# A change to a kernel

A Trainium2 kernel in Tile. Each change is traced through the code before it is run; then its result is given, and at the end why.

## The inputs

From the reference program:

~~~python
D_MODEL = 2048
BATCH = 1
SEQ = 256
DEPTH = 1
PLE_DIM = 256
BLK = 128
EPS = 1e-6
A_HEAD_DIM = 128
A_WIDTH = D_MODEL // 2
A_HEADS = A_WIDTH // A_HEAD_DIM
A_BRANCHES = ((128, 1), (512, 4), (2048, 16))
B_HEAD_DIM = 64
B_WIDTH = D_MODEL - A_WIDTH
B_HEADS = B_WIDTH // B_HEAD_DIM
B_GROUP = 8
B_KV_HEADS = B_HEADS // B_GROUP
B_WINDOW = 128
MIX_WIDTH = A_WIDTH + B_WIDTH
IN_COLS = 3 * A_WIDTH + B_WIDTH + 2 * B_KV_HEADS * B_HEAD_DIM
N_GROUPS = 4
EXPERTS_PER_GROUP = 8
N_EXPERTS = N_GROUPS * EXPERTS_PER_GROUP
TOP_K = 2
D_EXPERT = D_MODEL // 8
kernel_name = "hymba_dilated_sinkswa_hiermoe_ple"
_drawn_inputs = setup_inputs
def setup_inputs(seed: int = 0) -> dict:
    key = jax.random.key(seed)
    ks = jax.random.split(key, 20)
    def nrm(k, shape, scale):
        return jax.random.normal(k, shape, jnp.float32) * scale
    return {
        "x": nrm(ks[0], (BATCH, SEQ, D_MODEL), 1.0),
        "p": nrm(ks[1], (DEPTH, BATCH, SEQ, PLE_DIM), 1.0),
        "w_in": nrm(ks[2], (DEPTH, D_MODEL, IN_COLS), D_MODEL ** -0.5),
        "w_out": nrm(ks[3], (DEPTH, MIX_WIDTH, D_MODEL), MIX_WIDTH ** -0.5),
        "sinks": nrm(ks[4], (DEPTH, B_HEADS), 1.0),
        "g_mix": 1.0 + nrm(ks[5], (DEPTH, D_MODEL), 0.02),
        "g_moe": 1.0 + nrm(ks[6], (DEPTH, D_MODEL), 0.02),
        "g_ple": 1.0 + nrm(ks[7], (DEPTH, D_MODEL), 0.02),
        "g_final": 1.0 + nrm(ks[8], (D_MODEL,), 0.02),
        "w_grp": nrm(ks[9], (DEPTH, D_MODEL, N_GROUPS), D_MODEL ** -0.5),
        "b_grp": nrm(ks[10], (DEPTH, N_GROUPS), 0.01),
        "w_exp": nrm(ks[11], (DEPTH, D_MODEL, N_GROUPS, EXPERTS_PER_GROUP), D_MODEL ** -0.5),
        "b_exp": nrm(ks[12], (DEPTH, N_GROUPS, EXPERTS_PER_GROUP), 0.01),
        "w_gate": nrm(ks[13], (DEPTH, N_EXPERTS, D_MODEL, D_EXPERT), D_MODEL ** -0.5),
        "w_up": nrm(ks[14], (DEPTH, N_EXPERTS, D_MODEL, D_EXPERT), D_MODEL ** -0.5),
        "w_down": nrm(ks[15], (DEPTH, N_EXPERTS, D_EXPERT, D_MODEL), D_EXPERT ** -0.5),
        "w_ple": nrm(ks[16], (DEPTH, PLE_DIM, D_MODEL), PLE_DIM ** -0.5),
        "w_ple_gate": nrm(ks[17], (DEPTH, D_MODEL, D_MODEL), D_MODEL ** -0.5),
    }
def setup_inputs(seed=0):
    import zlib
    import numpy as np
    out = dict(_drawn_inputs(seed))
    spreads = {}
    factors = {'g_ple': 39.959, 'g_final': 8.194, 'b_grp': 5.384, 'b_exp': 4.703}
    for name, (base, spread) in spreads.items():
        noise = np.random.default_rng([zlib.crc32(name.encode()), seed]).standard_normal(out[name].shape)
        drawn = base * np.exp(spread * noise) if base else spread * noise
        out[name] = __import__('jax').numpy.asarray(drawn.astype(out[name].dtype))
    for name, factor in factors.items():
        out[name] = (out[name] * factor).astype(out[name].dtype)
    return out
~~~

## The kernel

This version passes the check below. Parts that the changes do not touch are left out, as marked.

~~~python
import math
import numpy as np
import concourse.bass as bass
import concourse.tile as tile
from concourse import bacc, bass_utils, mybir
from concourse._compat import with_exitstack
from concourse.masks import make_identity
F32 = mybir.dt.float32
F32R = mybir.dt.float32r
BF16 = mybir.dt.bfloat16
I32 = mybir.dt.int32
U32 = mybir.dt.uint32
AF = mybir.ActivationFunctionType
ALU = mybir.AluOpType
AX = mybir.AxisListType
PSUM = bass.MemoryType.PSUM
P = 128
S = 256
D = 2048
NT = 2
NC = D // P
IN_COLS = 4352
AH = 8
BH = 16
BP = BH // 2
NG = 4
EPG = 8
NE = NG * EPG
GW = 8
NL = GW + NE
DE = 256
CAP = 32
PLE = 256
EPS = 1e-6
BIG = 1.0e30
DELAYS = ((0, 0, 4, 5, 6), (0, 1, 2, 3, 4))
ROWS = (4, 5, 6, 7)
CUT = (2, 4, 6, 8)
BANKS = (0, 3), (1, 1)
UNITS = (((0, 1), (2, 3), (4, 5), (6, 7)), ((2, 3), (6, 7), (0, 1), (4, 5)))
W4 = 2
ON_V = (3, 7)
CUT_G = (6, 7)
LOOK = 4
SECOND = (0, 1)
BLOCKS = ((0, 512), (512, 512), (1024, 512), (1536, 256), (1792, 256))
CHUNK = [b // P for b, _ in BLOCKS]
WARM = (1, 1)
START = (6, 8)
PACE = ((0,) + (2,) * 7, (0,) + (2,) * 7, (2, 4, 4, 4), (4, 3, 1, 0))
QA, KA, VA, QB, KB = 0, 1024, 2048, 3072, 4096
class Ring:
    def __init__(self, nc):
        self.nc, self.slots, self.turn = nc, [], 0
    def grow(self, pool, n):
        self.slots += [[self.turn + 0.5, pool] for _ in range(n)]
    def tile(self, shape, name, dtype=F32, keep=False):
        self.turn += 1
        slot = min(self.slots, key=lambda s: s[0])
        slot[0] = math.inf if keep else self.turn
        self.last = slot
        return slot[1].tile(shape, dtype, name=name, tag="w")
    def load(self, view, shape, name):
        w = self.tile(shape, name)
        self.nc.sync.dma_start(w, view)
        return w
@with_exitstack
def layer(ctx, tc, T, out):
    nc = tc.nc
    V, A, G, PE = nc.vector, nc.scalar, nc.gpsimd, nc.tensor
# ... lines 71 to 73 left out
    const = ctx.enter_context(tc.tile_pool(name="const", bufs=1))
    ident = const.tile([P, P], F32, name="ident")
    ones = const.tile([P, P], F32, name="ones")
    eps = const.tile([P, 1], F32, name="eps")
    iota0 = const.tile([P, NE], F32, name="iota0")
    iota1 = const.tile([P, NE], F32, name="iota1")
    ones_b = const.tile([P, P], BF16, name="ones_b")
    triu_b = const.tile([P, P], BF16, name="triu_b")
    gmoe = const.tile([P, NC], F32, name="gmoe")
    gmoe_r = const.tile([P, NC], F32, name="gmoe_r")
    wcomb = const.tile([P, NT, NE], F32, name="wcomb")
    rank = const.tile([P, NT, NE], F32, name="rank")
    rstd1 = const.tile([P, NT], F32, name="rstd1")
    cnt_i = const.tile([P, 1], I32, name="cnt_i")
    sel = const.tile([P, P], F32, name="sel")
    brt = const.tile([P, NL], F32, name="brt")
    ss4 = const.tile([P, NT, 4], F32, name="ss4")
    hpool = ctx.enter_context(tc.tile_pool(name="hpool", bufs=1))
    h = hpool.tile([P, NT, D], F32, name="h")
    h_flat = h.rearrange("p t d -> p (t d)")
    ring1 = ctx.enter_context(tc.tile_pool(name="ring1", bufs=3))
    ring = Ring(nc)
    ring.grow(ring1, 3)
    pool_mix = tc.tile_pool(name="mix", bufs=1, reuse_waits="tile")
    mix = pool_mix.__enter__()
    mix_hi = mix.tile([P, NC, S], F32R, name="mix_hi")
    mix_lo = mix.tile([P, NC, S], F32R, name="mix_lo")
    gmix = mix.tile([P, NC], F32, name="gmix")
    sink = mix.tile([P, BH], F32, name="sink")
    nsink = mix.tile([P, BH], F32, name="nsink")
    wr = mix.tile([P, NC * NL + 96 - NL], F32, name="wr")
    wr_v = wr[:, 0 : NC * NL].rearrange("p (b c n) -> p b c n", b=4, c=4)
    def rows4(v):
        return v.rearrange("(b p c) -> p b c", b=4, c=4)
# ... lines 108 to 111 left out
    first = [ring.tile([P, 2, 4, 512], "w") for _ in range(2)]
    def load_x(b):
        cs = slice(b * 512, (b + 1) * 512)
        for t in range(NT):
            nc.sync.dma_start(h[:, t, cs], x[t * P : (t + 1) * P, cs])
# ... lines 117 to 126 left out
    def router_setup():
# ... lines 128 to 133 left out
        triu = qkv.tile([P, P], F32, name="triu", tag="bias", bufs=4)
# ... lines 135 to 145 left out
    pool_split = tc.tile_pool(name="split", bufs=4, reuse_waits="tile")
    split = pool_split.__enter__()
    pool_qkv = tc.tile_pool(name="qkv", bufs=1, reuse_waits="tile")
    qkv = pool_qkv.__enter__()
    pool_xn = tc.tile_pool(name="xn", bufs=1, side="right", reuse_waits="tile")
    xn = pool_xn.__enter__()
    xn_hi = xn.tile([P, NC, S], F32R, name="xn_hi")
    xn_lo = xn.tile([P, NC, S], F32R, name="xn_lo")
    pool_mm = tc.tile_pool(name="ps_mm", bufs=2, space=PSUM, reuse_waits="tile")
    ps_mm = pool_mm.__enter__()
    pool_at = tc.tile_pool(name="ps_at", bufs=1, space=PSUM, reuse_waits="tile")
    ps_at = pool_at.__enter__()
    dist = qkv.tile([P, 2 * P], F32, name="dist")
    nlc_a = qkv.tile([P, 2 * P], F32, name="nlc_a")
    nlc_b = qkv.tile([P, 2 * P], F32, name="nlc_b")
    def distance_tables():
        di = qkv.tile([P, 2 * P], I32, name="di", tag="bias", bufs=4)
        m4 = qkv.tile([P, 2 * P], I32, name="m4", tag="bias", bufs=4)
        cc = qkv.tile([P, 2 * P], F32, name="cc", tag="bias", bufs=4)
        tmp = qkv.tile([P, 2 * P], F32, name="tmp", tag="bias", bufs=4)
# ... lines 166 to 171 left out
        for mask in (3, 15):
            V.tensor_scalar(m4, di, mask, None, ALU.bitwise_and)
            V.tensor_scalar(tmp, m4, 0.0, None, ALU.is_equal)
            V.tensor_tensor(cc, cc, tmp, ALU.add)
        V.tensor_scalar(nlc_a, cc, 2.0, -math.log(2.0), ALU.is_equal, ALU.mult)
        V.tensor_scalar(tmp, cc, 3.0, -math.log(3.0), ALU.is_equal, ALU.mult)
        V.tensor_tensor(nlc_a, nlc_a, tmp, ALU.add)
        V.tensor_scalar(tmp, cc, 0.0, BIG, ALU.is_equal, ALU.mult)
        V.tensor_tensor(nlc_a, nlc_a, tmp, ALU.add)
        G.affine_select(nlc_a, nlc_a, [[-1, 2 * P]], ALU.is_ge, BIG, base=P, channel_multiplier=1)
    ssq = mix.tile([P, NT, 4], F32, name="ssq")
    rstd0 = mix.tile([P, NT], F32, name="rstd0")
    rb = qkv.tile([P, S], F32, name="rb")
    def x_block(b):
        h_v = h[:, :, b * 512 : (b + 1) * 512].rearrange("p t (q c) -> p t c q", c=4)
        for c in range(0, 4, 2):
            tp = ps_at.tile([P, 2, S], F32, name="tp", tag="S", bufs=2)
# ... lines 189 to 191 left out
            for k in range(2):
                n = 4 * b + c + k
                A.activation(xn_hi[:, n, :], tp[:, k, :], AF.Copy, scale=gmix[:, n : n + 1])
            for k in range(2):
                n = 4 * b + c + k
# ... lines 197 to 199 left out
    def x_squares(b):
        for t in range(NT):
            jk = qkv.tile([P, 512], F32, name="jk", tag="tt", bufs=2)
            hb = h[:, t, b * 512 : (b + 1) * 512]
            if t:
                V.tensor_tensor_reduce(jk, hb, hb, 1.0, 0.0, ALU.mult, ALU.add, ssq[:, t, b : b + 1])
            else:
                A.activation(jk, hb, AF.Square, accum_out=ssq[:, t, b : b + 1])
    def input_factor():
        V.tensor_reduce(rstd0, ssq, AX.X, ALU.add)
        A.activation(rstd0, rstd0, AF.Sqrt, bias=eps, scale=1.0 / D)
        V.reciprocal(rstd0, rstd0)
    def input_factor_rows():
        tp = ps_at.tile([P, 2, S], F32, name="tp", tag="S", bufs=2)
        for t in range(NT):
            rc = qkv.tile([P, P], F32, name="rc", tag="bias", bufs=4)
            V.tensor_scalar(rc, ones, rstd0[:, t : t + 1], None, ALU.mult)
            PE.matmul(tp[:, 0, t * P : (t + 1) * P], rc, ident, start=(t == 0), stop=True, skip_group_check=True)
        V.tensor_copy(rb, tp[:, 0, :])
    def split_w(wv, n):
        wh = split.tile([P, 512], F32R, name="wh", tag="wh")
        wl = split.tile([P, 512], F32R, name="wl", tag="wl")
        A.activation(wh[:, :n], wv, AF.Copy)
        V.tensor_tensor(wl[:, :n], wv, wh[:, :n].bitcast(F32), ALU.subtract)
        return wh, wl
# ... lines 225 to 242 left out
    def load_columns(col, n, b0, nb):
        w = ring.tile([P, nb, 4, n], "w")
        for b in range(nb):
            nc.sync.dma_start(w[:, b], w_in_v[:, b0 + b, :, col : col + n])
        return w
    def projection(col, n, token_major, w=None, ahead=()):
        ps = ps_mm.tile([P, 1024], F32, name="ps", tag="mm")
        nb = 2 if n == 512 else 4
        ahead = list(ahead)
        for b0 in range(0, 4, nb):
            w = w if w is not None and b0 == 0 else load_columns(col, n, b0, nb)
            for k in range(4 * nb):
                whl = ahead.pop(0) if ahead else split_w(w[:, k // 4, k % 4, :], n)
                chunk(ps, 4 * b0 + k, whl, n, token_major)
        return ps
    def scaled(dst, ps, scale):
        n = dst.shape[1]
        V.scalar_tensor_tensor(
            dst, ps, scale, rb.unsqueeze(1).to_broadcast([P, n, S]), ALU.mult, ALU.mult
        )
    kpad = qkv.tile([P, 2, 2, S], F32, name="kpad")
    vb = qkv.tile([P, NT, P], F32, name="vb")
    qb = qkv.tile([P, BP, S], F32, name="qb")
    with tc.manual_schedule():
        ps = ps_mm.tile([P, 1024], F32, name="ps", tag="mm")
        def cut(n):
            return split_w(first[n // 8][:, n // 4 % 2, n % 4, :], 512)
        idle = ps_at.tile([P, 512], F32, name="idle", tag="O")
# ... lines 271 to 292 left out
    ps = projection(KB, 256, False, kv_w, ahead)
# ... lines 294 to 296 left out
    vbt = qkv.tile([P, S], F32, name="vbt")
    V.tensor_tensor(vbt, ps[:, S : 2 * S], rb, ALU.mult)
    tp = ps_at.tile([P, 2, S], F32, name="tp", tag="S", bufs=2)
# ... lines 300 to 304 left out
    def head_bias(slope, nlc):
        nb = qkv.tile([P, 2 * P], F32, name="nb", tag="bias", bufs=4)
        G.tensor_scalar(nb, dist, slope, None, ALU.mult)
        G.tensor_tensor(nb, nb, nlc, ALU.add)
        return nb
    def normalise(pr, den, n):
        rec = qkv.tile([P, 4], F32, name="rec", tag="rec", bufs=3)
        V.reciprocal(rec[:, : 2 * n], den[:, : 2 * n])
        for i in range(n):
            V.tensor_scalar(pr[:, i, 0:P], pr[:, i, 0:P], rec[:, 2 * i : 2 * i + 1], None, ALU.mult)
            V.tensor_scalar(pr[:, i, P:384], pr[:, i, P:384], rec[:, 2 * i + 1 : 2 * i + 2], None, ALU.mult)
    def masked_exp(tt, pr, i, s0, s1, nb, first, nm, den):
        V.tensor_tensor_reduce(tt[:, i, 0:P], s0, nb[:, P : 2 * P], 1.0, first, ALU.add, ALU.min, nm[:, 2 * i : 2 * i + 1])
        V.tensor_tensor_reduce(tt[:, i, P:384], s1, nb, 1.0, first, ALU.add, ALU.min, nm[:, 2 * i + 1 : 2 * i + 2])
        A.activation(pr[:, i, 0:P], tt[:, i, 0:P], AF.Exp, bias=nm[:, 2 * i : 2 * i + 1], scale=-1.0, accum_out=den[:, 2 * i : 2 * i + 1])
        A.activation(pr[:, i, P:384], tt[:, i, P:384], AF.Exp, bias=nm[:, 2 * i + 1 : 2 * i + 2], scale=-1.0, accum_out=den[:, 2 * i + 1 : 2 * i + 2])
    def probs_t(pr, i):
        tp = ps_at.tile([P, 512], F32, name="tpp", tag="T")
        for b in range(3):
            PE.transpose(tp[:, b * P : (b + 1) * P], pr[:, i, b * P : (b + 1) * P], ident)
        pt = qkv.tile([P, 384], F32, name="pt", tag="pt", bufs=3)
        A.copy(pt, tp[:, 0:384])
        return pt
    def put_mixed(kc, o):
        A.activation(mix_hi[:, kc, :], o, AF.Copy)
        V.tensor_tensor(mix_lo[:, kc, :], o, mix_hi[:, kc, :].bitcast(F32), ALU.subtract)
    def head_a(hd, q, k, v, i):
        s = ps_at.tile([P, 512], F32, name="s", tag="S", bufs=2)
# ... lines 333 to 335 left out
        tt = qkv.tile([P, 2, 384], F32, name="tt", tag="tt", bufs=2)
        nm = qkv.tile([P, 4], F32, name="nm", tag="nm", bufs=3)
        den = qkv.tile([P, 4], F32, name="den", tag="den", bufs=3)
# ... lines 339 to 341 left out
        o = ps_at.tile([P, 512], F32, name="o", tag="O")
# ... lines 343 to 345 left out
    def pair_b(j):
        kv = j // 4
        s0 = ps_at.tile([P, 512], F32, name="s0", tag="S", bufs=2)
        s1 = ps_at.tile([P, 512], F32, name="s1", tag="S", bufs=2)
        PE.matmul(s0[:, 0:S].rearrange("p (i k) -> p i k", i=2), qb[:, j, 0:P], kpad[:, kv, :, 0:P], start=True, stop=True)
        PE.matmul(s1, qb[:, j, P:S], kpad[:, kv].rearrange("p i k -> p (i k)"), start=True, stop=True)
        tt = qkv.tile([P, 2, 384], F32, name="tt", tag="tt", bufs=2)
        nm = qkv.tile([P, 4], F32, name="nm", tag="nm", bufs=3)
        den = qkv.tile([P, 4], F32, name="den", tag="den", bufs=3)
        es = qkv.tile([P, 4], F32, name="es", tag="es", bufs=3)
# ... lines 356 to 366 left out
        o = ps_at.tile([P, 512], F32, name="o", tag="O")
# ... lines 368 to 372 left out
        put_mixed(AH + j, o[:, 0:S])
    def proj_fm(col, dst, scale):
        scaled(dst, projection(col, 512, False).rearrange("p (f s) -> p f s", f=4), scale)
    proj_fm(QB + 512, qb[:, 4:8, :], -(64.0 ** -0.5))
    for half in range(2):
        qa = qkv.tile([P, 4, S], F32, name="qa", tag="qa", bufs=2)
        ka = qkv.tile([P, 4, S], F32, name="ka", tag="ka", bufs=2)
        va = qkv.tile([P, NT, 512], F32, name="va", tag="va", bufs=1)
        pairs = iter(range(BP) if half == 0 else ())
        for _, j in zip(range(3), pairs):
            pair_b(j)
# ... lines 384 to 389 left out
        ps = projection(VA + 512 * half, 512, True)
        for t in range(NT):
            A.activation(va[:, t, :], ps[:, t * 512 : (t + 1) * 512], AF.Copy, scale=rstd0[:, t : t + 1])
        for i in range(4):
            head_a(4 * half + i, qa, ka, va, i)
        if half == 0:
            with tc.manual_schedule():
                router_setup()
    pool_xn.__exit__(None, None, None)
    ring.grow(ctx.enter_context(tc.tile_pool(name="ring2", bufs=2, side="right", reuse_waits="tile")), 2)
    pool_qkv.__exit__(None, None, None)
    ring.grow(ctx.enter_context(tc.tile_pool(name="ring3", bufs=3, side="right", reuse_waits="tile")), 3)
    lg = ps_at.tile([P, 512], F32, name="lg", tag="O")
    work = tc.tile_pool(name="work", bufs=1, reuse_waits="tile")
    wk = work.__enter__()
    w_out_v = w_out.rearrange("(k p) n -> p k n", p=P)
    for cb in range(4):
        ps = ps_mm.tile([P, 1024], F32, name="ps", tag="mm")
        for k0 in (8, 0):
            w = ring.load(w_out_v[:, k0 : k0 + 8, cb * 512 : (cb + 1) * 512], [P, 8, 512], "w")
            for k in range(8):
                kc = k0 + k
                wh, wl = split_w(w[:, k, :], 512)
                for t in range(NT):
                    o = ps[:, t * 512 : (t + 1) * 512]
                    mh = mix_hi[:, kc, t * P : (t + 1) * P]
                    ml = mix_lo[:, kc, t * P : (t + 1) * P]
                    PE.matmul(o, mh, wh, start=(kc == 8), stop=False, skip_group_check=True)
                    PE.matmul(o, mh, wl, start=False, stop=False, skip_group_check=True)
                    PE.matmul(o, ml, wh, start=False, stop=(kc == 7), skip_group_check=True)
        for t in range(NT):
            hb = h[:, t, cb * 512 : (cb + 1) * 512]
            V.tensor_tensor(hb, ps[:, t * 512 : (t + 1) * 512], hb, ALU.add)
            hb_v = hb.rearrange("p (q c) -> p c q", c=4)
            tp = ps_at.tile([P, 4, P], F32, name="tp", tag="S", bufs=2)
            for c in range(4):
                PE.transpose(tp[:, c, :], hb_v[:, c, :], ident)
            jk = ps_at.tile([P, 512], F32, name="jk", tag="T")
            if t:
                V.tensor_tensor_reduce(jk, hb, hb, 1.0, 0.0, ALU.mult, ALU.add, ss4[:, t, cb : cb + 1])
            else:
                A.activation(jk, hb, AF.Square, accum_out=ss4[:, t, cb : cb + 1])
            ht = wk.tile([P, 4, P], F32, name="ht", tag="ht", bufs=3)
            A.copy(ht, tp)
# ... lines 434 to 438 left out
        if cb == 2:
            A.activation(rstd1[:, 0:1], ss4[:, 0, cb : cb + 1], AF.Sqrt)
    work.__exit__(None, None, None)
    pool_split.__exit__(None, None, None)
    pool_mix.__exit__(None, None, None)
    ha = ctx.enter_context(tc.tile_pool(name="hacc", bufs=1, reuse_waits="tile"))
    hid_all = ha.tile([P, NE, 2, CAP], F32, name="hid_all")
    acc = [ha.tile([P, NT, 512], F32, name="acc0")]
    ring.grow(ctx.enter_context(tc.tile_pool(name="ring4", bufs=2, reuse_waits="tile")), 2)
    pool_exs = tc.tile_pool(name="exs", bufs=1, reuse_waits="tile")
    exs = pool_exs.__enter__()
    pool_ex = tc.tile_pool(name="ex", bufs=1, reuse_waits="tile")
    exq = pool_ex.__enter__()
    ss = const.tile([P, NT], F32, name="ss")
    V.tensor_reduce(ss, ss4, AX.X, ALU.add)
    A.activation(rstd1, ss, AF.Sqrt, bias=eps, scale=1.0 / D)
    V.reciprocal(rstd1, rstd1)
    spare = hid_all[:, 8:16].rearrange("p e c r -> p (e c r)")
    L = spare[:, 0 : NT * NL].rearrange("p (t n) -> p t n", t=NT)
# ... lines 458 to 461 left out
    gix = const.tile([P, NT, 8], U32, name="gix")
    eix = const.tile([P, NT, 8], U32, name="eix")
    ohg = const.tile([P, NT, NG], F32, name="ohg")
    M = const.tile([P, NT, NE], BF16, name="M")
    both = range(NT)
    for t in both:
        V.scalar_tensor_tensor(L[:, t, :], lg[:, t * 96 : t * 96 + NL], rstd1[:, t : t + 1], brt, ALU.mult, ALU.add)
    pool_at.__exit__(None, None, None)
    pool_mm.__exit__(None, None, None)
    psk = ctx.enter_context(tc.tile_pool(name="ps_ks", bufs=1, space=PSUM, reuse_waits="tile"))
    pool_pe = tc.tile_pool(name="ps_ex", bufs=2, space=PSUM, reuse_waits="tile")
    pse = pool_pe.__enter__()
    def busy(v, n):
        idle = psk.tile([P, 512], F32, name="idle", tag="tp")
        for _ in range(n):
            PE.matmul(idle[0:32, :], v, h[:, 0, 0:512], start=True, stop=True)
# ... lines 478 to 485 left out
    V.scalar_tensor_tensor(
        le.rearrange("p t (g e) -> p t g e", g=NG), ohg.unsqueeze(3).to_broadcast([P, NT, NG, EPG]), -BIG,
        L[:, :, GW:NL].rearrange("p t (g e) -> p t g e", g=NG), ALU.mult, ALU.add,
    )
    for t in both:
# ... lines 491 to 497 left out
    )
    V.tensor_tensor(M, eq[:, :, 0, :], eq[:, :, 1, :], ALU.add)
    cu = psk.tile([P, 512], F32, name="cu", tag="dn")
    PE.matmul(cu[:, 0 : 2 * NE], triu_b, M.rearrange("p t e -> p (t e)"), start=True, stop=False, skip_group_check=True)
    PE.matmul(cu[:, NE : 2 * NE], ones_b, M[:, 0, :], start=False, stop=True, skip_group_check=True)
    V.tensor_tensor(rank, cu[:, 0 : 2 * NE].rearrange("p (t e) -> p t e", t=NT), M, ALU.mult)
    pg = const.tile([P, NT], F32, name="pg")
    ngm = const.tile([P, NT], F32, name="ngm")
    w1 = const.tile([P, NT], F32, name="w1")
    w2 = const.tile([P, NT], F32, name="w2")
    ex = const.tile([P, NT], F32, name="ex")
    cmax = const.tile([P, 1], F32, name="cmax")
    def weights():
        V.tensor_scalar(ngm, gmax[:, :, 0], -1.0, None, ALU.mult)
        for t in both:
            A.activation(ohg[:, t, :], L[:, t, 0:NG], AF.Exp, bias=ngm[:, t : t + 1], accum_out=pg[:, t : t + 1])
        V.reciprocal(pg, pg)
        V.tensor_tensor(ex, emax[:, :, 1], emax[:, :, 0], ALU.subtract)
        A.activation(ex, ex, AF.Exp)
        V.tensor_scalar(w1, ex, 1.0, None, ALU.add)
        V.reciprocal(w1, w1)
        V.tensor_tensor(w1, w1, pg, ALU.mult)
        V.tensor_tensor(w2, w1, ex, ALU.mult)
        for t in both:
            V.tensor_scalar(wcomb[:, t, :], eq[:, t, 1, :], w2[:, t : t + 1], None, ALU.mult)
            V.scalar_tensor_tensor(wcomb[:, t, :], eq[:, t, 0, :], w1[:, t : t + 1], wcomb[:, t, :], ALU.mult, ALU.add)
        PE.matmul(cu[:, 2 * NE : 3 * NE], ones_b, M[:, 0, :], start=False, stop=False, skip_group_check=True)
        PE.matmul(cu[:, 2 * NE : 3 * NE], ones_b, M[:, 1, :], start=False, stop=True, skip_group_check=True)
        V.tensor_reduce(cmax, cu[:, 2 * NE : 3 * NE], AX.X, ALU.max)
        V.tensor_copy(cnt_i, cmax)
# ... lines 528 to 533 left out
    n_groups = NE // 4
    def spread(v, t, g):
        return v[:, t, 4 * g : 4 * g + 4].unsqueeze(2).to_broadcast([P, 4, CAP])
    def take(steps, n):
        for _ in zip(range(n), steps):
            pass
    agenda = []
    clock = [0]
    def gather(g, xg):
        gr = exq.tile([P, NT, P], F32, name="gr", tag="gr")
        for t in range(NT):
            V.tensor_tensor(gr[:, t, :].rearrange("p (e r) -> p e r", e=4), spread(rank, t, g), io4, ALU.is_equal)
            V.tensor_scalar(gr[:, t, :], gr[:, t, :], rstd1[:, t : t + 1], None, ALU.mult)
        for c in range(0, NC, 4):
            px = pse.tile([P, 4, P], F32, name="px", tag="px")
            for k in range(4):
                for t in range(NT):
                    PE.matmul(px[:, k, :], h_v[:, t, c + k, :], gr[:, t, :], start=(k == 0 and t == 0), stop=(t == 1), skip_group_check=True)
            V.tensor_tensor(xg[:, c : c + 4, :], px, gmoe[:, c : c + 4].unsqueeze(2).to_broadcast([P, 4, P]), ALU.mult)
            yield
    def gather_first(xg):
        gr = exs.tile([P, NT, CAP], F32, name="gr0", tag="pw")
        rows = acc[0][:, 1, :]
        ps = pse.tile([P, 512], F32, name="px0", tag="px")
        tp = pse.tile([P, 4, P], F32, name="px1", tag="px")
# ... lines 559 to 578 left out
    def load_expert(e):
        ws = []
        for name, v in (("wg", w_gate[e]), ("wu", w_up[e])):
            w = ring.tile([P, NC, DE], name)
            if e:
                nc.sync.dma_start(w, v.rearrange("(p c) f -> p c f", c=NC))
            else:
                nc.sync.dma_start(w.rearrange("p (b c) f -> p b c f", b=4), v.rearrange("(b p c) f -> p b c f", b=4, c=4))
            ws.append(w)
        return ws
    def hidden(e, xg):
        q = e % 4
        ws = load_expert(e)
        gu = pse.tile([P, 2, DE], F32, name="gu", tag="gu")
        gs = exq.tile([P, 2, DE], F32, name="gs", tag="gs")
        gt = psk.tile([P, 4, P], F32, name="gt", tag="tp")
        for k, i in [(k, i) for k in range(2) for i in range(4)]:
            for j in range(4):
                c = 4 * i + j if e else 4 * j + i
                PE.matmul(
                    gu[32 * j : 32 * j + 32, k, :], xg[:, c, 32 * q : 32 * q + 32] if e else xg[:, i, j, :], ws[k][:, c, :],
                    start=(i == 0 and k == 0), stop=(i == 3), skip_group_check=True,
                )
            if i == 3:
                if k:
                    V.tensor_copy(gs[:, k, :], gu[:, k, :])
                else:
                    A.copy(gs[:, k, :], gu[:, k, :])
            yield
# ... lines 608 to 616 left out
    def load_down(g, b):
        w = ring.tile([P, 2, 4, 512], "wd")
        for c in range(2):
            nc.sync.dma_start(
                w[:, c], w_down[4 * g : 4 * g + 4].rearrange("e (p c) d -> c p e d", c=2)[c, :, :, 512 * b : 512 * b + 512]
            )
        return w
    def place_weights(g, gw):
        for t in range(NT):
            gv = gw[:, t, :].rearrange("p (e r) -> p e r", e=4)
            V.tensor_tensor(gv, spread(rank, t, g), io4, ALU.is_equal)
            V.tensor_tensor(gv, gv, spread(wcomb, t, g), ALU.mult)
        return gw
    def places(g, pw):
        gw = place_weights(g, exs.tile([P, NT, P], F32, name="gw", tag="gw"))
        tp = psk.tile([P, 512], F32, name="tpw", tag="tp")
        for t in range(NT):
            PE.transpose(tp[:, t * P : (t + 1) * P], gw[:, t, :], ident)
        A.copy(pw, tp[:, 0:S])
    def products(dn, g, wd):
        for c in range(2):
            for q in range(4):
                PE.matmul(
                    dn[32 * q : 32 * q + 32, :], hid_all[:, 4 * g + q, c, :], wd[:, c, q, :],
                    start=(c == 0), stop=(c == 1),
                )
    def down(g, wd, y):
        dn = psk.tile([P, 512], F32, name="dn", tag="dn")
        products(dn, g, wd)
        A.copy(y, dn)
    def spread_rows(g, b, y, pw):
        for t in range(NT):
            sc = psk.tile([P, 512], F32, name="sc", tag="sc", bufs=2)
            PE.matmul(sc, pw[:, t * P : (t + 1) * P], y, start=True, stop=True)
            a = acc[b][:, t, :]
            V.tensor_tensor(a, h[:, t, 0:512] if g == 0 and b == 0 else a, sc, ALU.add)
    def overflow():
        wov = hid_all[:, NE - 1].rearrange("p t e -> p t e")
        V.tensor_scalar(wov, rank, float(CAP), None, ALU.is_gt)
        V.tensor_tensor(wov, wov, wcomb, ALU.mult)
        for t in range(NT):
            mt = exq.tile([P, NC, P], F32, name="mt", tag="xg")
            for c in range(NC):
                px = pse.tile([P, P], F32, name="pxm", tag="px")
                sc = exs.tile([P, P], F32, name="scm", tag="gw")
                V.tensor_scalar(sc, h_v[:, t, c, :], rstd1[:, t : t + 1], None, ALU.mult)
                PE.transpose(px, sc, ident)
                V.tensor_scalar(mt[:, c, :], px, gmoe[:, c : c + 1], None, ALU.mult)
            with tc.For_i(0, NE, 1) as i:
                we = w1[:, 0:1]
                V.tensor_copy(we, wov[:, t, bass.ds(i, 1)])
                gu = pse.tile([P, 2, DE], F32, name="guf", tag="gu")
                for c in range(0, NC, 2):
                    for k, src in enumerate((w_gate, w_up)):
                        w = exs.tile([P, 2, DE], F32, name="wf", tag="y")
# ... lines 672 to 674 left out
                hf = exq.tile([P, DE], F32, name="hf", tag="gr")
# ... lines 676 to 678 left out
                tp = psk.tile([P, 512], F32, name="tpf", tag="tp")
                for c in range(2):
                    PE.transpose(tp[:, c * P : (c + 1) * P], hf.rearrange("p (q c) -> p c q", c=2)[:, c, :], ident)
                hft = exs.tile([P, 2, P], F32, name="hft", tag="gw")
                V.tensor_copy(hft.rearrange("p c t -> p (c t)"), tp[:, 0:S])
                for j in range(8):
                    wd = exs.tile([P, 2, DE], F32, name="wdf", tag="y")
                    nc.sync.dma_start(wd, w_down[bass.ds(i, 1)].rearrange("o (p c) d -> p (o c) d", c=2)[:, :, DE * j : DE * j + DE])
                    sc = psk.tile([P, 512], F32, name="scf", tag="sc", bufs=2)
                    for c in range(2):
                        PE.matmul(sc[:, 0:DE], hft[:, c, :], wd[:, c, :], start=(c == 0), stop=(c == 1))
                    hb = acc[j // 2][:, t, DE * (j % 2) : DE * (j % 2) + DE]
                    V.tensor_tensor(hb, hb, sc[:, 0:DE], ALU.add)
    def embedding():
        pin = late[:, D : 2 * D - 512].rearrange("p (t d) -> p t d", t=NT)[:, :, 0:PLE]
        pt = late[:, 2 * D - 512 :].rearrange("p (c t) -> p c t", c=2)
        wple = ring.tile([P, 2, D], "wple", keep=True)
        slot = ring.last
        nc.sync.dma_start(pin, T["p"][0, 0].rearrange("(t q) d -> q t d", q=P))
        nc.sync.dma_start(wple, T["w_ple"][0].rearrange("(q c) n -> q c n", c=2))
        pin_v = pin.rearrange("p t (q c) -> p t c q", c=2)
        px = psk.tile([P, 2, S], F32, name="pxp", tag="sc", bufs=2)
# ... lines 701 to 704 left out
        for n in range(8):
            t, j = n % 2, n // 2
            sc = psk.tile([P, 512], F32, name="scp", tag="sc", bufs=2)
            for c in range(2):
                PE.matmul(sc, pt[:, c, t * P : (t + 1) * P], wple[:, c, 512 * j : 512 * j + 512], start=(c == 0), stop=(c == 1))
            A.copy(emb[:, j // 2, t, 512 * (j % 2) : 512 * (j % 2) + 512], sc)
            if n == 7:
                slot[0] = ring.turn
            yield
    def load_gain():
        for (base, n), first in zip(BLOCKS, CHUNK):
            c = n // P
            G.dma_start(gple[:, first : first + c], T["g_ple"][0][base : base + n].rearrange("(p c) -> p c", c=c))
    for g in range(n_groups):
        if g == n_groups - 1:
            rest = ring.tile([P, 4, NT, 512], "acc", keep=True)
# ... lines 721 to 723 left out
            worst = nc.values_load(cnt_i[0:1, 0:1], min_val=0, max_val=S)
            with tc.If(worst > CAP):
                overflow()
        xg = exq.tile([P, NC, P], F32, name="xg", tag="xg")
# ... lines 728 to 733 left out
        if g == 2:
            late = ring.tile([P, 2 * D], "late", keep=True)
            emb = ring.tile([P, 2, NT, 1024], "emb", keep=True)
# ... lines 737 to 746 left out
        pw = exs.tile([P, S], F32, name="pw", tag="pw")
        places(g, pw)
        y = exs.tile([P, 512], F32, name="y", tag="y")
# ... lines 750 to 754 left out
    fin = ctx.enter_context(tc.tile_pool(name="fin", bufs=1, reuse_waits="tile"))
    split = ctx.enter_context(tc.tile_pool(name="split2", bufs=3, reuse_waits="tile"))
    psf = ctx.enter_context(tc.tile_pool(name="ps_fin", bufs=2, space=PSUM, reuse_waits="tile"))
    n_hi = ring.tile([P, NC, S], "n_hi", F32R, True)
    n_lo = ring.tile([P, NC, S], "n_lo", F32R, True)
    gfin = late[:, 0:D]
    z = h
    ss4 = fin.tile([P, NT, 4], F32, name="ss4f")
    ss5 = fin.tile([P, NT, len(BLOCKS)], F32, name="ss5")
    rstd2 = fin.tile([P, NT], F32, name="rstd2")
    def block(b):
        base, n = BLOCKS[b]
        return acc[base // 512][:, :, base % 512 : base % 512 + n]
    def operand(b):
        chunks = BLOCKS[b][1] // P
        a_v = block(b).rearrange("p t (q c) -> p t c q", c=chunks)
        for c in range(0, chunks, 2):
            tp = psk.tile([P, 2, S], F32, name="tpn", tag=("tp", "sc")[c // 2], bufs=1 + c // 2)
# ... lines 773 to 775 left out
            for k in range(2):
                n = CHUNK[b] + c + k
                A.activation(n_hi[:, n, :], tp[:, k, :], AF.Copy, scale=gple[:, n : n + 1])
            for k in range(2):
                n = CHUNK[b] + c + k
# ... lines 781 to 784 left out
    def squares(b):
        for t in range(NT):
            jk = split.tile([P, 512], F32, name="jk", tag="wl")
            A.activation(jk[:, : BLOCKS[b][1]], block(b)[:, t, :], AF.Square, accum_out=ss5[:, t, b : b + 1])
    def load_gate(b, part):
        base, n = BLOCKS[b]
        chunks = n // P
        width = 4096 // chunks
        rows = T["w_ple_gate"][0][base : base + n].rearrange("(q c) n -> q c n", c=chunks)
        w = ring.tile([P, chunks, width], "wpg", F32, True)
        slot = ring.last
        for c in range(0, chunks, chunks // 2):
            cs = slice(c, c + chunks // 2)
            nc.sync.dma_start(w[:, cs], rows[:, cs, part * width : (part + 1) * width])
        return w, slot
    def load_last(w, cbs):
        rows = T["w_ple_gate"][0][BLOCKS[-1][0] :].rearrange("(q c) n -> q c n", c=2)
        for cb in cbs:
            nc.sync.dma_start(w[:, :, cols(cb)], rows[:, :, cols(cb)])
    def gate_part(o, t, n, whl, start, stop):
        nh = n_hi[:, n, t * P : (t + 1) * P]
        nl = n_lo[:, n, t * P : (t + 1) * P]
        PE.matmul(o, nh, whl[0], start=start, stop=False, skip_group_check=True)
        PE.matmul(o, nh, whl[1], start=False, stop=False, skip_group_check=True)
        PE.matmul(o, nl, whl[0], start=False, stop=stop, skip_group_check=True)
    def cols(cb):
        return slice(cb * 512, (cb + 1) * 512)
    def cuts():
        for b in range(len(BLOCKS) - 1):
            chunks = BLOCKS[b][1] // P
            for part in range(chunks // 2):
                w, slot = load_gate(b, part)
                for n in range(8):
                    i, k = n // chunks, n % chunks
                    if b == len(BLOCKS) - 2:
                        i = (i + 2) % 4
                    whl = split_w(w[:, k, 512 * i : 512 * i + 512], 512)
# ... lines 822 to 824 left out
    def last_cuts(w):
        w_hi = ring.tile([P, 8, 512], "w_hi", F32R, True)
        w_lo = ring.tile([P, 8, 512], "w_lo", F32R, True)
        for n in range(8):
            wv = w[:, n % 2, 512 * (n // 2) : 512 * (n // 2) + 512]
            A.activation(w_hi[:, n, :], wv, AF.Copy)
            (G if n in CUT_G else V).tensor_tensor(w_lo[:, n, :], wv, w_hi[:, n, :].bitcast(F32), ALU.subtract)
            yield w_hi[:, n, :], w_lo[:, n, :]
    class Ahead:
        def __init__(self, pieces, n):
            self.pieces, self.n, self.ready = pieces, n, []
        def look(self, n):
            while len(self.ready) < n:
                p = next(self.pieces, None)
                if p is None:
                    break
                self.ready.append(p)
        def next(self):
            self.look(self.n + 1)
            return self.ready.pop(0)
    def gate(pieces):
        for b in range(len(BLOCKS) - 1):
            chunks = BLOCKS[b][1] // P
            for cb in range(4) if b < len(BLOCKS) - 2 else (2, 3, 0, 1):
                ps = psf.tile([P, 1024], F32, name="ps", tag="mm")
                for k in range(chunks):
                    whl = pieces.next()
                    for t in range(NT):
                        gate_part(ps[:, t * 512 : (t + 1) * 512], t, CHUNK[b] + k, whl, k == 0, k == chunks - 1)
                    if k == chunks - 1:
                        zb = z[:, :, cols(cb)]
                        pv = ps.rearrange("p (t n) -> p t n", t=NT)
                        if b:
                            if b == len(BLOCKS) - 2 and cb < 2:
                                held_ps[cb] = pv
                                zb = (pv, zb)
                            else:
                                zb = (zb, zb)
                            V.tensor_tensor(zb[0], pv, zb[1], ALU.add)
                        else:
                            A.copy(zb, pv)
                    yield
    def at(delay, f):
        agenda.append((clock[0] + delay, len(agenda), f))
    def tick(n):
        clock[0] += n
        for due in sorted(a for a in agenda if 0 <= a[0] <= clock[0]):
            due[2]()
            agenda[due[1]] = (-1, due[1], None)
    def factor(dst, ss):
        V.tensor_reduce(dst, ss, AX.X, ALU.add)
        V.tensor_scalar(dst, dst, 1.0 / D, EPS, ALU.mult, ALU.add)
        G.tensor_tensor(dst, dst, mhalf, ALU.pow)
    def finish(t, cb, ps):
        i = 4 * t + cb
        sg = late[:, D + 512 * (i % 4) : D + 512 * (i % 4) + 512]
        eb = emb[:, cb // 2, t, 512 * (cb % 2) : 512 * (cb % 2) + 512]
        a = acc[cb][:, t, :]
        E = V if i in ON_V else G
        d = DELAYS[E is V]
        at(d[0], lambda: A.activation(sg, ps, AF.Sigmoid, scale=rstd2[:, t : t + 1]))
        at(d[1], lambda: E.tensor_tensor(sg, sg, eb, ALU.mult))
        at(d[2], lambda: V.tensor_tensor(a, a, sg, ALU.add))
        at(d[3], lambda: A.activation(sg, a, AF.Square, accum_out=ss4[:, t, cb : cb + 1]))
        if cb == 3:
            r = fin.tile([P, 1], F32, name="r", tag="r", bufs=2)
            at(d[4], lambda: factor(r, ss4[:, t, :]))
            for c in range(4):
                at(ROWS[c], lambda c=c: finish_rows(t, c, r))
    def finish_rows(t, cb, r):
        o = z[:, t, cols(cb)]
        V.scalar_tensor_tensor(o, acc[cb][:, t, :], r, gfin[:, cols(cb)], ALU.mult, ALU.mult)
        nc.sync.dma_start(out[t * P : (t + 1) * P, cols(cb)], o)
    def last_operand(t, tp):
        a_v = block(4)[:, t, :].rearrange("p (q c) -> p c q", c=2)
        for k in range(2):
            PE.transpose(tp[:, t, k, :], a_v[:, k, :], ident)
        ts = slice(t * P, (t + 1) * P)
        for k in range(2):
            n = CHUNK[4] + k
            A.activation(n_hi[:, n, ts], tp[:, t, k, :], AF.Copy, scale=gple[:, n : n + 1])
        for k in range(2):
            n = CHUNK[4] + k
            V.scalar_tensor_tensor(
                n_lo[:, n, ts], tp[:, t, k, :], gple[:, n : n + 1], n_hi[:, n, ts].bitcast(F32), ALU.mult, ALU.subtract
            )
        jk = split.tile([P, 512], F32, name="jk", tag="wl")
        A.activation(jk[:, : BLOCKS[4][1]], block(4)[:, t, :], AF.Square, accum_out=ss5[:, t, 4:5])
        factor(rstd2[:, t : t + 1], ss5[:, t, :])
    def bank(t, cb, tag):
        ps = psk.tile([P, 512], F32, name="ps", tag=tag, bufs=2 if tag == "sc" else 1)
        PE.matmul(ps, n_hi[0:1, 0, 0:P], n_hi[0:1, 0:2, :].rearrange("p c t -> p (c t)"), start=True, stop=True)
        A.copy(ps, z[:, t, cols(cb)])
        return ps
    nc.sync.dma_start(late[0:1, D:], T["g_final"].unsqueeze(0))
    for j in range(4):
        tp = psk.tile([P, 512], F32, name="tpg", tag="sc", bufs=2)
        PE.matmul(tp, ones[0:1, :], late[0:1, D + 512 * j : D + 512 * j + 512], start=True, stop=True)
        A.copy(gfin[:, 512 * j : 512 * j + 512], tp)
    A.activation(rstd2[:, 0:1], eps, AF.Sigmoid)
    wrow = brt[:, NC : NC + n_groups]
    mhalf = brt[:, NC + n_groups : NC + n_groups + 1]
    G.memset(mhalf, -0.5)
    held_ps = {}
    held = [v[:, 12:16, :][:, g % 4, :] for v in (n_hi, n_lo) for g in range(4)]
    pw_all = {g: late[:, D + 256 * i : D + 256 * i + 256] for i, g in enumerate((0, 1, 4, 5))}
    y_all = late[:, D + 1024 : D + 1536]
    def whole(gs, b):
        return b == len(BLOCKS) - 1 and gs[0] in pw_all
    y_hi = fin.tile([P, 512], F32R, name="y_hi")
    y_lo = fin.tile([P, 512], F32R, name="y_lo")
    def weigh(g):
        gw = place_weights(g, late[:, D + 1536 : D + 1792].rearrange("p (t q) -> p t q", t=NT))
        yield
        tp = psk.tile([P, 512], F32, name="tpw", tag="sc", bufs=2)
        for t in range(NT):
            PE.transpose(tp[:, t * P : (t + 1) * P], gw[:, t, :], ident)
        V.tensor_reduce(wrow[:, g : g + 1], tp[:, 0:S], AX.X, ALU.add)
        V.tensor_scalar(held[g], tp[:, 0:S], 0.0, None, ALU.is_gt)
        if g in pw_all:
            A.copy(pw_all[g], tp[:, 0:S])
        yield
    def load_rows(gs, b):
        base, n = BLOCKS[b]
        w = ring.tile([P, 2, 4 * len(gs), n], "wd")
        for c in range(2):
            nc.sync.dma_start(
                w[:, c],
                w_down[4 * gs[0] : 4 * gs[-1] + 4].rearrange("e (p c) d -> c p e d", c=2)[c, :, :, base : base + n],
            )
        return w
    def down_rows(gs, b, wd, tag):
        n = BLOCKS[b][1]
        dn = psk.tile([P, 512], F32, name="dn", tag=tag)
        parts = [slice(n * j, n * j + n) for j in range(len(gs))]
        for j, g in enumerate(gs):
            products(dn[:, parts[j]], g, wd[:, :, 4 * j : 4 * j + 4, :])
        if whole(gs, b):
            A.copy(y_all[:, : n * len(gs)], dn[:, : n * len(gs)])
            return
        for part, g in zip(parts, gs):
            w = wrow[:, g : g + 1]
            A.activation(y_hi[:, part], dn[:, part], AF.Copy, scale=w)
            V.scalar_tensor_tensor(y_lo[:, part], dn[:, part], w, y_hi[:, part].bitcast(F32), ALU.mult, ALU.subtract)
    def last_rows_in(gs, b, wd):
        n = BLOCKS[b][1]
        dn = [psk.tile([P, 512], F32, name="dn", tag=tag, bufs=k) for tag, k in (("tp", 1), ("sc", 2))]
        sc = psk.tile([P, 512], F32, name="sc", tag="sc", bufs=2)
        for j, g in enumerate(gs):
            products(dn[j][:, 0:n], g, wd[:, :, 4 * j : 4 * j + 4, :])
            A.copy(y_all[:, n * j : n * j + n], dn[j][:, 0:n])
        for j, g in enumerate(gs):
            for t in range(NT):
                PE.matmul(
                    sc[:, n * t : n * t + n], pw_all[g][:, t * P : (t + 1) * P], y_all[:, n * j : n * j + n],
                    start=(j == 0 and t == 0), stop=(j == 1), skip_group_check=True,
                )
        ab = block(b)
        for t in range(NT):
            V.tensor_tensor(ab[:, t, :], ab[:, t, :], sc[:, n * t : n * t + n], ALU.add)
    def add_rows(gs, b):
        n = BLOCKS[b][1]
        ab = block(b)
        for t in range(0, NT, 512 // n):
            sc = psk.tile([P, 512], F32, name="sc", tag="sc", bufs=2)
            ts = range(t, t + 512 // n)
            for i, u in enumerate(ts):
                o = sc[:, n * i : n * i + n]
                terms = [
                    (rows, y, n * j)
                    for j, g in enumerate(gs)
                    for rows, y in (((pw_all[g], y_all),) if whole(gs, b) else ((held[g], y_hi), (held[g], y_lo)))
                ]
                for j, (rows, y, lo) in enumerate(terms):
                    PE.matmul(
                        o, rows[:, u * P : (u + 1) * P], y[:, lo : lo + n],
                        start=(j == 0), stop=(j == len(terms) - 1), skip_group_check=True,
                    )
            a = ab[:, t : t + 512 // n, :]
            V.tensor_tensor(a, a, sc.rearrange("p (t n) -> p t n", n=n), ALU.add)
    take(weigh(0), 2)
    with tc.manual_schedule():
        pieces = Ahead(cuts(), 2)
        steps = gate(pieces)
        for b in range(1, len(BLOCKS)):
            op = operand(b - 1)
            if b < 3:
                units = [(g,) for g in range(n_groups)]
            else:
                units = UNITS[b - 3]
            for u, gs in enumerate(units):
                final = b == 4 and u == len(units) - 1
                if final:
                    w_last = ring.tile([P, 2, D], "wpg", F32, True)
                    last = Ahead(last_cuts(w_last), 0)
                    load_last(w_last, range(W4))
                wd = load_rows(gs, b)
# ... lines 1022 to 1026 left out
                if final:
                    last.look(CUT[0])
                    take(steps, 99)
                    banks = {(0, 2): bank(0, 2, "dn")}
                    last.look(CUT[1])
                    last_rows_in(gs, b, wd)
                    break
                down_rows(gs, b, wd, ("tp", "dn")[(len(units) - 1 - u) % 2])
                if u == 0:
                    for _ in range(2):
                        take(op, 1)
                        take(steps, b > 1)
                take(steps, PACE[b - 1][u])
                if u == 1:
                    squares(b - 1)
                if b == 1 and u < 7:
                    take(nxt, 1)
                add_rows(gs, b)
        last.look(CUT[2])
        tp = psk.tile([P, NT, 2, P], F32, name="tpn", tag="tp")
        banks[0, 3] = bank(0, 3, "sc")
        last_operand(0, tp)
        last.look(CUT[3])
        for t in range(NT):
            for cb in range(4):
                if t == 0:
                    last.look(min(8, 2 * cb + LOOK))
                if (t, cb) == SECOND:
                    last_operand(1, tp)
                if (t, cb) == BANKS[0]:
                    banks[1, 2] = bank(1, 2, "sc")
                if (t, cb) == BANKS[1]:
                    banks[1, 3] = bank(1, 3, "dn")
                ps = held_ps[cb][:, t, :] if cb < 2 else banks[t, cb]
                for k in range(2):
                    gate_part(ps, t, 14 + k, last.ready[2 * cb + k], False, k == 1)
                    tick(1)
                finish(t, cb, ps)
        tick(99)
NAMES = (
    "x", "p", "w_in", "w_out", "sinks", "g_mix", "g_moe", "g_ple", "g_final", "w_grp", "b_grp",
    "w_exp", "b_exp", "w_gate", "w_up", "w_down", "w_ple", "w_ple_gate",
)
def kernel(**inputs):
    arrays = {f"in_{n}_dram": np.ascontiguousarray(inputs[n]) for n in NAMES}
    nc = bacc.Bacc("TRN2", target_bir_lowering=False, num_devices=1)
    T = {
        n: nc.dram_tensor(f"in_{n}_dram", arrays[f"in_{n}_dram"].shape, F32, kind="ExternalInput").ap()
        for n in NAMES
    }
    out = nc.dram_tensor("out_0_dram", (1, S, D), F32, kind="ExternalOutput").ap()
    with tile.TileContext(nc) as tc:
        layer(tc, T, out[0])
    r = bass_utils.run_bass_kernel_spmd(nc, [arrays], core_ids=[0])
    return r.results[0]["out_0_dram"]
~~~

## The check

Each version is built for the chip and then run in the instruction-level simulator with its race detector on. The run must end, and the outputs must be finite and agree with the reference within bounds. A version can fail by a data race, a semaphore race, a deadlock, NaN or inf, wrong values, a read of memory that it has not written, or a refusal by the build. The simulator fills memory that was never written with NaN and refuses most reads of bytes that still belong to an earlier tile. Tile gives a tile its slot at its first write; tiles of one tag take their slots in the order in which the code first writes them, while other ready work may be reordered; a deadlock over slots is found when the kernel is built.

## Change 1, to the kernel above

~~~diff
--- before.py
+++ after.py
@@ -33,14 +33,14 @@
 PLE = 256
 EPS = 1e-6
 BIG = 1.0e30
-DELAYS = ((0, 0, 4, 5, 6), (0, 1, 2, 3, 4))
-ROWS = (4, 5, 6, 7)
-CUT = (2, 4, 6, 8)
+DELAYS = (((0, 0, 4, 5, 6), (0, 1, 2, 3, 4)), ((0, 0, 4, 7, 6), (0, 1, 2, 3, 4)))
+ROWS = ((5, 7, 9, 11), (5, 6, 7, 8))
+CUT = (3, 4, 6, 8)
 BANKS = (0, 3), (1, 1)
 UNITS = (((0, 1), (2, 3), (4, 5), (6, 7)), ((2, 3), (6, 7), (0, 1), (4, 5)))
 W4 = 2
 ON_V = (3, 7)
-CUT_G = (6, 7)
+CUT_G = (4, 6)
 LOOK = 4
 SECOND = (0, 1)
 BLOCKS = ((0, 512), (512, 512), (1024, 512), (1536, 256), (1792, 256))
@@ -881,7 +881,7 @@
         eb = emb[:, cb // 2, t, 512 * (cb % 2) : 512 * (cb % 2) + 512]
         a = acc[cb][:, t, :]
         E = V if i in ON_V else G
-        d = DELAYS[E is V]
+        d = DELAYS[t][E is V]
         at(d[0], lambda: A.activation(sg, ps, AF.Sigmoid, scale=rstd2[:, t : t + 1]))
         at(d[1], lambda: E.tensor_tensor(sg, sg, eb, ALU.mult))
         at(d[2], lambda: V.tensor_tensor(a, a, sg, ALU.add))
@@ -890,7 +890,7 @@
             r = fin.tile([P, 1], F32, name="r", tag="r", bufs=2)
             at(d[4], lambda: factor(r, ss4[:, t, :]))
             for c in range(4):
-                at(ROWS[c], lambda c=c: finish_rows(t, c, r))
+                at(ROWS[t][c], lambda c=c: finish_rows(t, c, r))
     def finish_rows(t, cb, r):
         o = z[:, t, cols(cb)]
         V.scalar_tensor_tensor(o, acc[cb][:, t, :], r, gfin[:, cols(cb)], ALU.mult, ALU.mult)
~~~

### Trace

1. The hunks, in order.
- `DELAYS`: one table per `t`; t=0 is unchanged, and for t=1 on GpSimd d[3] goes from 5 to 7. Touches `sg`, `acc`, `ss4`.
- `ROWS`: one per `t`, (5,7,9,11) and (5,6,7,8). Touches `r`, `z`, `out`.
- `CUT[0]` goes from 2 to 3: one more `last_cuts` piece is traced early. Touches `w_last`, `w_hi`, `w_lo`.
- `CUT_G` goes from (6,7) to (4,6): piece 4 moves to GpSimd, piece 7 to VectorE.
- `d = DELAYS[t][E is V]` and `ROWS[t][c]`: the indexing that matches.
No pool, tag or shape changes.

2. The clock. Each (t, cb) calls `tick(1)` twice and then `finish`, so with i = 4t+cb, `finish` runs at clock 2i+2, taking the printed ticks alone from 0. Tile derives dependencies from trace order, so the order of the agenda decides the values. `tick` runs entries sorted by (time, index). `ON_V = (3, 7)` puts i=3 and i=7 on VectorE.

3. Due times as sigmoid, mult, add, square.
- i=0: 2, 2, 6, 7
- i=1: 4, 4, 8, 9
- i=2: 6, 6, 10, 11
- i=3: 8, 9, 10, 11; factor 12; rows 13, 15, 17, 19
- i=4: 10, 10, 14, 17
- i=5: 12, 12, 16, 19
- i=6: 14, 14, 18, 21
- i=7: 16, 17, 18, 19; factor 20; rows 21, 22, 23, 24

The last single tick reaches clock 16. `finish(1, 3)` follows, and `tick(99)` runs the rest in sorted order.

4. Reuse of `sg`. The slot is `i % 4`. Does a late square collide with the next sigmoid? Slot 0: square at 7, next sigmoid due at 10. Slot 1: 9 against 12. Slot 2: 11 against 14. Slot 3: 11 against 16. Blocks 4 to 7 have no successor, so their later squares overwrite nothing needed.

5. The factor for t=0. `factor(r, ss4[:, 0, :])` is due at 12. Its four columns are written at 7, 9, 11 and 11, all earlier. The first `finish_rows` at 13 reads `r` after its write at 12.

6. The factor for t=1. `V.tensor_reduce(dst, ss, AX.X, ALU.add)` reads `ss4[:, 1, 0:4]` at time 20. The writer is `A.activation(sg, a, AF.Square, accum_out=ss4[:, t, cb : cb + 1])`. Column 0 is written at 17, column 1 at 19, column 3 at 19. Column 2 (i=6) is due at 14+7 = 21; before the change it was 14+5 = 19. In `tick(99)` the entry at 20 sorts before the entry at 21, so the reduce is traced before the write of `ss4[:, 1, 2]`.

7. Could the clock count be off? `finish(1, 2)` and `finish(1, 3)` are separated by exactly two `tick(1)` calls in the printed loop. With c the clock at `finish(1, 2)`, the square is due at c+7 and the factor at c+2+4 = c+6. The inversion holds for any starting value.

8. Who wrote those bytes earlier? `ss4 = fin.tile([P, NT, 4], F32, name="ss4f")` rebinds the name to a new tile; the earlier `ss4` in `const` is another tile. Among the printed lines, the square in `finish` is its only writer. So the reduce reads 4 bytes per partition that this tile has not written. Tile treats the later square as a write after a read and orders it behind the reduce, so this is not a race, and the read precedes the write on every schedule.

9. What do the bytes hold? `fin` opens late, after `split`, `mix`, `qkv` and `work` have closed; lines 750 to 754, just before it, are left out. Its address cannot be formed from the printed lines. If the bytes belonged to a released tile, the simulator refuses the read. If they were never touched, they hold the simulator's NaN fill. A pool opened after so many closed pools most likely sits on reused bytes.

10. `r` has `bufs=2` and two tiles, so the t=0 rows at 17 and 19 keep their own slot. `finish_rows(0, c)` writes `z[:, 0, cols(c)]` from 13 on; `bank(1, 2)` and `bank(1, 3)` read `z[:, 1, ...]`, which is disjoint.

11. `CUT[0] = 3`. Piece n=2 reads `w[:, 0, 512:1024]`, column block 1. `load_last(w_last, range(W4))` with `W4 = 2` loads blocks 0 and 1 ahead of it, which covers the read. Where blocks 2 and 3 are loaded is not printed; `CUT[1:]` is unchanged.

12. `CUT_G`. Piece 4 on GpSimd reads `wv` and `w_hi` and writes `w_lo`, all ring tiles in SBUF, so the rule in the Trainium skill's "PSUM — Partial Sum Buffer" that GpSimd cannot touch PSUM is respected. Its inputs come from a DMA and from ScalarE, which Tile orders by semaphore. Piece 7 on VectorE takes the form of pieces 0 to 3, with both inputs starting at partition 0.

13. Weighing. Steps 4, 5 and 10 to 12 close. The one fault is the reduce over `ss4[:, 1, :]` traced before column 2 is written, certain on every schedule. It should surface as a read of unwritten or stale memory at that reduce.

Verdict before the run: it reads memory that it has not written, or goes out of bounds (chance of passing: 2 in 100).

### Result

The version read memory that it had not written, or went out of bounds.

~~~text
RuntimeError: Attempt to read data for sbuf tensor ss4f_6558 (id: 881) accessed memory that's potentially conflicting with
  - pw_6517 (line 747, id: 876)
~~~

## Trying a fix

Step 6 found it. `ss4f_6558` is the `ss4` whose column 2 the factor reads at 20, before the square at 21; `pw_6517` (line 747) is the earlier `exs` tile on those bytes. A factor at 21 sorts after that square and keeps the new delay 7.

~~~diff
--- before.py
+++ after.py
@@ -34,5 +34,5 @@
 EPS = 1e-6
 BIG = 1.0e30
-DELAYS = (((0, 0, 4, 5, 6), (0, 1, 2, 3, 4)), ((0, 0, 4, 7, 6), (0, 1, 2, 3, 4)))
+DELAYS = (((0, 0, 4, 5, 6), (0, 1, 2, 3, 4)), ((0, 0, 4, 7, 6), (0, 1, 2, 3, 5)))
 ROWS = ((5, 7, 9, 11), (5, 6, 7, 8))
 CUT = (3, 4, 6, 8)
~~~

At clock 21 the ties go by agenda index: the square of i=6 was queued by the earlier `finish`, the factor before the rows. So all four columns are written before the reduce, and `r` before the first row at 21. For t=0 the factor stays at 12. No tile or pool changes. The remaining risk lies in the new values of `CUT` and `CUT_G`, which the first fault may have hidden; their operands appear loaded in time. Chance of passing: 93 in 100.

The patched version passed the check.

The run confirms that a factor at 21, queued after the square of i=6, reads four written columns; the patched version was not run on a chip. The patch cures the fault and keeps the new delay 7. It gives up one clock between the factor and the first row, now both at 21. Lowering the 7 to 6 would also do, by a tie at 20. `CUT` and `CUT_G` passed along with it, but no run tested either alone.

## Why change 1 failed

Tile draws its dependencies from trace order, and `tick` sets that order by sorting the agenda on due time, then on index. The rule comes from the code: every column of `ss4[:, t, :]` must be written in the trace before `factor` reduces it. The old delay 5 kept it by one clock.

A chip would be harmed too (not run): the code sums a stale value in place of the squares of 512 of 2048 columns, so `r` is wrong for rows 128 to 255 of `out`.

The trace in hindsight. Step 6 decided it. Step 7 made this independent of the starting clock, and step 8 ruled out an earlier writer among the printed lines.

Step 9 rested on a likelihood about the address of `fin`; the message settles it: the bytes last belonged to `pw`, so the read was refused. Step 11 left the load of column blocks 2 and 3 unprinted. The patched version keeps `CUT = (3, 4, 6, 8)` and `CUT_G = (4, 6)`, which supports steps 11 and 12 in the simulator. The trace named no second fault, and none showed.

To carry over. When a change alters a delay in a table that sets the trace order, compute the due time of every writer of a per-block statistic and compare it with the due time of the reduce that reads all the blocks, including blocks that use a different row of the table.
